# A change to a kernel

A Trainium2 kernel in raw Bass. Each change is traced through the code before it is run; then its result is given, and at the end why.

## The inputs

From the reference program:

~~~python
D_MODEL = 2048
BATCH = 1
SEQ = 256
DEPTH = 1
CTX_LEN = 256
GRID_W = 64
ATTN_HEADS = 8
ATTN_HEAD_DIM = 64
ATTN_VALUE_DIM = 2 * ATTN_HEAD_DIM
ATTN_WIDTH = ATTN_HEADS * ATTN_VALUE_DIM
QK_WIDTH = 2 * ATTN_HEADS * ATTN_HEAD_DIM
ROPE_THETA = 10000.0
Q_BLOCK = 128
POOL_WINDOWS = (2, 4, 8, 16)
POOL_GROUPS = len(POOL_WINDOWS)
POOL_WIDTH = D_MODEL // 2
POOL_GROUP_DIM = POOL_WIDTH // POOL_GROUPS
N_BRANCHES = 2
D_FF = 4 * D_MODEL
EPS = 1e-6
Q_OFF = 0
K_OFF = Q_OFF + QK_WIDTH
V_OFF = K_OFF + QK_WIDTH
P_OFF = V_OFF + ATTN_WIDTH
G_OFF = P_OFF + POOL_WIDTH
IN_WIDTH = G_OFF + N_BRANCHES * D_MODEL
DEPTH_2 = 2
N_MIXERS = 3
HEAD_DIM = 64
ROPE_DIM = HEAD_DIM // 4
ROPE_THETA_2 = 500000.0
NORM_EPS = 1e-5
A_HEADS = D_MODEL // HEAD_DIM
A_KV_HEADS = A_HEADS // 8
A_GROUP = A_HEADS // A_KV_HEADS
A_WIDTH = A_HEADS * HEAD_DIM
A_KV_WIDTH = A_KV_HEADS * HEAD_DIM
A_IN = 2 * A_WIDTH + 2 * A_KV_WIDTH
A_WINDOW = 128
A_QBLOCK = 128
B_HEADS = D_MODEL // HEAD_DIM
def setup_inputs(seed=0):
    out = dict(first_inputs(seed))
    for name, value in second_inputs(seed + 1).items():
        if name != "x":
            out[name + "_2"] = value
    return out
def setup_inputs(seed=0):
    import zlib
    import numpy as np
    out = dict(_drawn_inputs(seed))
    spreads = {}
    factors = {'q_norm_w': 4.414,
     'k_norm_w': 3.638,
     'lambda_q1': 8.0,
     'lambda_q2': 3.935,
     'norm_w_2': 8.0,
     'final_norm_w_2': 2.784,
     'a_sinks_2': 8.0,
     'b_cmp_k_pos_2': 8.0,
     'b_cmp_k_w1_2': 3.632,
     'b_cmp_k_w2_2': 3.637,
     'b_cmp_v_pos_2': 6.603}
    for name, (base, spread) in spreads.items():
        noise = np.random.default_rng([zlib.crc32(name.encode()), seed]).standard_normal(out[name].shape)
        drawn = base * np.exp(spread * noise) if base else spread * noise
        out[name] = __import__('jax').numpy.asarray(drawn.astype(out[name].dtype))
    for name, factor in factors.items():
        out[name] = (out[name] * factor).astype(out[name].dtype)
    return out
~~~

## The kernel

This version passes the check below. Parts that the changes do not touch are left out, as marked.

~~~python
from contextlib import ExitStack
import concourse.bass as bass
import concourse.mybir as mybir
import numpy as np
F32, F32R, I32 = mybir.dt.float32, mybir.dt.float32r, mybir.dt.int32
ACT = mybir.ActivationFunctionType
ALU = mybir.AluOpType
AX = mybir.AxisListType
P = 128
D = 2048
KT = D // P
NW = 512
UK = 4
L = 256
T = L // P
# ... lines 16 to 19 left out
HD = 64
# ... lines 21 to 29 left out
UNIT, GROUP = {}, {}
# ... lines 31 to 39 left out
FRONT_PRODUCTS = [(b, rows) for b, (name, _) in enumerate(FRONT) for rows in range(2 if name in "kv" else 1)]
# ... lines 41 to 64 left out
BUILD = {}
_b = 0
for _name, _nb in BUILDS:
    BUILD[_name] = _b
# ... lines 69 to 83 left out
def plus(base, step, i):
    return base if i is None else base + step * i
def dit_kernel(nc, a, out):
    ctx = ExitStack()
    sb = lambda n, s, d=F32: ctx.enter_context(nc.sbuf_tensor(n, s, d))
    sem = lambda n: ctx.enter_context(nc.semaphore(n))
    v3 = lambda ap, n: ap.rearrange("p (t n) -> p t n", n=n)
    raw = sb("raw", [P, 4, UK, NW])
    whi = sb("whi", [P, 2, UK, NW], F32R)
    wlo = sb("wlo", [P, 2, UK, NW], F32R)
    xhi = sb("xhi", [P, KT, L], F32R)
    xlo = sb("xlo", [P, KT, L], F32R)
    with nc.sbuf_tensor("hhi", [P, 8, L], F32R) as hhi, nc.sbuf_tensor("hlo", [P, 8, L], F32R) as hlo:
        pass
    qkv = sb("qkv", [P, 10240])
    with nc.sbuf_tensor("front", [P, 8192], F32), nc.sbuf_tensor("ghi", [P, KT, L], F32R) as ghi, \
            nc.sbuf_tensor("glo", [P, KT, L], F32R) as glo:
        pass
    with nc.sbuf_tensor("front2", [P, 12288], F32), nc.sbuf_tensor("chi", [P, 4, L], F32R) as chi, \
            nc.sbuf_tensor("clo", [P, 4, L], F32R) as clo:
        pass
    arena = sb("arena", [P, 16384])
    res, rows, big = arena[:, 0:4096], arena[:, 4096:8192], arena[:, 8192:16384]
# ... lines 107 to 143 left out
    band = rows[:, 2048:4096].rearrange("p (s g n) -> p s g n", s=2, g=4)
# ... lines 145 to 147 left out
    prob = v3(rows[:, 0:1024], NW)
    probT = rows[:, 1792:2304]
    slab2 = v3(rows[:, 3072:3840], P)
    slab = v3(rows[:, 1024:1792], P)
    slabT = rows[:, 2304:3072]
    orow, osq = v3(rows[:, 3840:4096], VD), sb("osq", [P, VD])[:, :]
# ... lines 154 to 157 left out
    mix_tile = lambda kt: 2 * (kt // 4) + kt % 2 + 8 * (kt % 4 // 2)
    ga_b, gm_b = qkv[:, 4096:6144], qkv[:, 6144:8192]
    gate_sum = (qkv[:, 8192:8704], qkv[:, 8832:9344])
    hid = v3(rows[:, 0:2048], W1)
# ... lines 162 to 180 left out
    ATTN["a"].update(
        qT=queries_of(qT_a), kT=(kT_a, kT_a), gate=qkv[:, 6144:7168], half=4 * [qkv[:, 7168:8192]], norm=qkv[:, 9216:9472],
        norm_w=qkv[:, 7168:7424].rearrange("p (t n) -> p t n", t=T),
        prob=[rows[:, 1040 * n:1040 * (n + 1)] for n in range(2)], probT=(rows[:, 2080:3104], qkv[:, 8192:9216]),
        o=8 * [rows[:, 3104:3616]], v=lambda g, u, k: kv_a[:, k, 256 + g * HD:256 + (g + 1) * HD],
        masks=(causal[:, 0:P], windowed))
    half_b = [big[:, 3072:4096]] + [qT_b[:, 1024 * n:1024 * (n + 1)] for n in range(3)]
    ATTN["b"].update(
        qT=queries_of(qT_b), kT=(kTs, kTw), gate=qkv[:, 9216:10240], half=half_b, norm=tab[:, 384:640],
        norm_w=z2[:, 0, 0:256].rearrange("p (t n) -> p t n", t=T),
        prob=[rows[:, 1024 * n:1024 * (n + 1)] for n in range(2)], probT=(rows[:, 2048:3072], rows[:, 3072:4096]),
# ... lines 192 to 196 left out
    w1c = v3(rows, 256)
# ... lines 198 to 205 left out
    acc = ctx.enter_context(nc.psum_tensor("acc", [P, 4, NW], F32))
# ... lines 207 to 211 left out
    hi_ready, lo_ready = sem("hi_ready"), sem("lo_ready")
# ... lines 213 to 215 left out
    hi_rounded, xt_ready = sem("hi_rounded"), sem("xt_ready")
# ... lines 217 to 253 left out
    def front_destination(p):
        b, rows = FRONT_PRODUCTS[p % 12]
        name, j = FRONT[b]
        return front_out[name, rows][:, :, j * NW:(j + 1) * NW]
    def front_done(eng, p):
        (quarter, n) = divmod(p, 12)
        b, rows = FRONT_PRODUCTS[n]
        if FRONT[b][0] in "kv" and rows == 0:
# ... lines 262 to 265 left out
    def chained(eng, signal):
        count = [0, 0]
        def link(ins, i=None):
            count[0] += 1
            ins.then_inc(signal, 1)
            eng.wait_ge(signal, plus(count[0], count[1], i))
        def looped(per, turns):
            count[1] = per
            start = count[0]
            def end():
                assert count[0] - start == per, (count[0] - start, per)
                count[0], count[1] = start + per * turns, 0
# ... lines 278 to 281 left out
    def _(sp):
        count = {"load": 0, "plain": 0, "mod": 0, "sum": 0}
        def load(kind, src, narrow=False):
# ... lines 285 to 287 left out
            if n >= 4:
                before = LOADS[0:n - 3]
                if before[-1] == "plain":
                    sp.wait_ge(lo_ready, 2 * before.count("plain"))
# ... lines 292 to 357 left out
        for t, half, through, n in ((0, 0, final_act, 1), (0, 1, final_act, 2), (1, 0, final_dve, 1), (1, 1, final_act, 3)):
            cols = slice(half * W1, (half + 1) * W1)
# ... lines 360 to 363 left out
    def _(pool):
# ... lines 365 to 385 left out
        def root_of_output(n, i=None):
            pool.wait_ge(mean_ready, plus(n + 1, 3, i))
            pool.tensor_tensor(rstd_o, mean_o, neghalf[:, 0:1], ALU.pow).then_inc(rstd_ready, 1)
        def root(n, width, i=None, per=0, first=0):
            pool.wait_ge(mean_ready, plus(n + 1, per, i))
            at = slice(first, first + width)
            pool.tensor_tensor(rstd[:, at], mean[:, at], neghalf[:, 0:width], ALU.pow).then_inc(rstd_ready, 1)
        root(RMS["rows"], 2)
# ... lines 394 to 398 left out
        pool.wait_ge(turned, BUILD["mix"])
# ... lines 400 to 417 left out
        for t in range(T):
            root(RMS["mlp"] + t, 1, first=t)
        pool.wait_ge(xt_ready, BUILD["hidden"])
# ... lines 421 to 452 left out
    def _(act):
# ... lines 454 to 456 left out
        def split_halves(first, n, i=None, per=0, loads=0):
            loads = loads or per
            for k, half in ((h // 2, h % 2) for h in range(first, first + n)):
                if k < UNITS:
                    n = LOAD_OF_UNIT[k]
                    if half == 0:
                        act.wait_ge(raw_in[n % 4], plus(16 * (n // 4 + 1), 4 * loads, i))
                    if k >= 2:
                        act.wait_ge(units_used, plus(2 * k - 3 + half, 2 * per, i))
                    on = slice(half * UK // 2, (half + 1) * UK // 2)
                    act.activation(whi[:, k % 2, on], raw[:, n % 4, on], ACT.Copy).then_inc(hi_ready, 1)
        def split(u, n, i=None, per=0, loads=0):
            split_halves(2 * u, 2 * n, i, per, loads)
        def group_done(last, i=None, per=0):
            act.wait_ge(units_used, plus(2 * last + 2, 2 * per, i))
        def banks(g):
            return acc[:, 2 * (g % 2):2 * (g % 2) + 2, :]
        def build(g, k, dst, scale=None, shift=None, i=None, per=0):
            bank = turn[:, g % 2, :]
            act.wait_ge(turned, plus(g + 1, per, i))
            out2 = dst[:, k:k + 2, :].rearrange("p k n -> p (k n)")
            if scale is None:
                act.activation(out2, bank, ACT.Copy).then_inc(hi_rounded, 1)
            elif shift is None:
                for n in range(2):
                    ins = act.activation(dst[:, k + n, :], bank[:, n * L:(n + 1) * L], ACT.Copy, scale=scale(k + n))
                ins.then_inc(hi_rounded, 1)
            else:
                if g % 8 >= 2:
                    act.wait_ge(xt_ready, g - 1)
# ... lines 487 to 490 left out
                act.activation(out2, mtmp[:, g % 2, :], ACT.Copy).then_inc(hi_rounded, 1)
# ... lines 492 to 512 left out
        def front_build(n):
            quarter, rows, pair = n // 4, n // 2 % 2, n % 2
            scale, shift = ((scale_x, shift_x), (scale_ctx, shift_ctx))[rows]
            dst = (xhi[:, 4 * quarter + 2 * pair:4 * quarter + 2 * pair + 2, :], chi[:, 2 * pair:2 * pair + 2, :])[rows]
            act.wait_ge(turned, n + 1)
            act.wait_ge(cond_ready, quarter + 1)
            if n >= 2:
                act.wait_ge(xt_ready, n - 1)
            if rows:
                act.wait_ge(units_used, 16 * quarter)
            for c in range(2):
                kt = 4 * quarter + 2 * pair + c
                ins = act.activation(mtmp[:, n % 2, c * L:(c + 1) * L], turn[:, n % 2, c * L:(c + 1) * L], ACT.Identity,
                                     scale=scale[:, kt:kt + 1], bias=shift[:, kt:kt + 1])
            link(ins)
            act.activation(dst.rearrange("p k n -> p (k n)"), mtmp[:, n % 2, :], ACT.Copy).then_inc(hi_rounded, 1)
# ... lines 529 to 572 left out
        u0, g0 = UNIT["att"], GROUP["att"]
        def copy_pool(g):
            act.wait_ge(y_done, g + 1)
            for d in range(2):
                ins = act.activation(dT[:, 2 * g + d, :], acc[:, 3, d * L:(d + 1) * L], ACT.Copy,
# ... lines 578 to 590 left out
        for h in range(HEADS1):
            act.wait_ge(slab_turned, 1 + (h + 1))
            act.activation(slabT, aux_flat[:, 0:768], ACT.Copy).then_inc(slabT_ready, 1)
            def exponentials(t):
                act.wait_ge(max1, plus(t + 1, T, h))
# ... lines 596 to 599 left out
            def copy_probs(t):
                act.wait_ge(attn_turned, plus(t + 1, T, h))
                act.activation(probT, aux[:, 0, :], ACT.Copy).then_inc(attnT_ready, 1)
            def copy_output(t):
                act.wait_ge(head_out, plus(t + 1, T, h))
                act.activation(orow[:, t, :], acc[:, 2, 0:VD], ACT.Copy).then_inc(head_sq, 1)
# ... lines 606 to 628 left out
        def build_mix(i):
            for g in (2 * i, 2 * i + 1):
                build(BUILD["mix"] + g, mix_tile(2 * g), ghi, lambda k: 0.5)
        u0 = UNIT["up"]
# ... lines 633 to 637 left out
        def squares(n, group, junk, tiles=range(T)):
            cols = slice(n * NW, (n + 1) * NW)
            for t in tiles:
                if len(tiles) == 1 and t == 0:
                    act.wait_ge(first_rows_added, 1 if group < GROUP["mlp"] else 2)
# ... lines 643 to 646 left out
        def build_rows(g, t, k, dst):
            act.wait_ge(turned, BUILD["mlp"] + g + 1)
            if g >= 2:
                act.wait_ge(xt_ready, BUILD["mlp"] + g - 1)
# ... lines 651 to 655 left out
            act.activation(dst[:, k:k + 4, t * P:(t + 1) * P], v3(mtmp[:, g % 2, :], P), ACT.Copy).then_inc(hi_rounded, 1)
# ... lines 657 to 663 left out
        u0 = 2 * UNIT["mlp"]
# ... lines 665 to 673 left out
        for g in range(4, 8):
            build(BUILD["mlp"] + g, 2 * g, xhi, lambda k: scale_x[:, k:k + 1], lambda k: shift_x[:, k:k + 1])
            if g < 6:
                split_halves(u0 + g, 1)
        def quarter(e, u0, b0, loads=16):
# ... lines 679 to 681 left out
            def hidden(g):
                build(b0 + g, 2 * g, hhi, i=e, per=4)
# ... lines 684 to 693 left out
            for n in range(4):
                split(u0 + 10 + 2 * n, 1, e, 16, loads)
                if e is None and n:
                    for g in (2 * n - 2, 2 * n - 1):
                        build(BUILD["a"] + g, 2 * g, xhi, norm_a)
                split(u0 + 11 + 2 * n, 1, e, 16, loads)
            if e is not None:
# ... lines 701 to 710 left out
        with act.Fori(0, 4) as e:
            quarter(e, UNIT["mlp"], BUILD["hidden"], loads=20)
        with act.Fori(0, 3) as e:
            quarter(e, UNIT["mlp"] + 4 * 16, BUILD["hidden"] + 4 * 4)
        quarter(None, UNIT["mlp"] + 7 * 16, BUILD["hidden"] + 7 * 4)
# ... lines 716 to 721 left out
        u0 = UNIT["a_in"]
        for g in range(5):
            if g == 0:
                split(u0 + 2, 1)
                for n in (6, 7):
                    build(BUILD["a"] + n, 2 * n, xhi, norm_a)
# ... lines 728 to 741 left out
        def attention(name):
# ... lines 743 to 766 left out
            def gate_tanhs(g):
                act.wait_ge(acc_freed, GROUP[at["z"]] + g + 1)
                act.wait_ge(taken, r0 + 2 * g)
                act.activation(at["gate"], at["half"][g], ACT.Tanh).then_inc(gate_tanh, 1)
# ... lines 771 to 796 left out
        for i in range(3, 16):
            split(UNIT["a_out"] + i + 2, 1)
            for g in NEXT_ROWS.get(i, ()):
                build(BUILD["b"] + g, 2 * g, xhi, norm_b)
        u0, g0 = UNIT["b_att"], GROUP["b_att"]
        for n in range(4):
            if n == 0:
                split(u0 + 2, 1)
                for g in (6, 7):
                    build(BUILD["b"] + g, 2 * g, xhi, norm_b)
# ... lines 807 to 813 left out
            if n < 3:
                scaled(kv6[:, :, n * NW:(n + 1) * NW], banks(g0 + n), ACT.Copy, norm).then_inc(acc_freed, 1)
            else:
                act.activation(gT, banks(g0 + 3)[:, 0, 0:L], ACT.Copy).then_inc(gT_ready, 1)
# ... lines 818 to 846 left out
        for u in range(16):
            split(u0 + 13 + u + 2, 1)
            if u == 0:
                act.wait_ge(gates_turned, 1)
                scaled(gate_b, v3(banks(g0 + 3)[:, 1, 0:L], P)[:, :, 0:B_GATES], ACT.Sigmoid, norm).then_inc(acc_freed, 1)
            if u in STEPS:
                step(*STEPS[u])
            if u % 4 == 3:
                group_done(u0 + 13 + u)
                scaled(q2[:, :, u // 4 * NW:(u // 4 + 1) * NW], banks(g0 + u // 4), ACT.Copy, norm_q).then_inc(acc_freed, 1)
# ... lines 857 to 861 left out
        for t in range(T):
# ... lines 863 to 865 left out
            for half in range(t, 2):
                part = rows3[:, t, half * W1:(half + 1) * W1]
                act.activation(part, part, ACT.Copy, scale=rstd[:, t:t + 1]).then_inc(final_act, 1)
    @block.vector
    def _(dve):
# ... lines 871 to 873 left out
        def split_halves(first, n, i=None, per=0):
            for k, half in ((h // 2, h % 2) for h in range(first, first + n)):
                if k < UNITS:
                    on = slice(half * UK // 2, (half + 1) * UK // 2)
                    dve.wait_ge(hi_ready, plus(2 * k + 1 + half, 2 * per, i))
                    dve.tensor_tensor(wlo[:, k % 2, on], raw[:, LOAD_OF_UNIT[k] % 4, on], whi[:, k % 2, on].bitcast(F32), ALU.subtract)\
                       .then_inc(lo_ready, 1)
        def split(u, n, i=None, per=0):
            split_halves(2 * u, 2 * n, i, per)
        def group_done(last, i=None, per=0):
            dve.wait_ge(units_used, plus(2 * last + 2, 2 * per, i))
        def banks(g):
            return acc[:, 2 * (g % 2):2 * (g % 2) + 2, :]
        def build(g, k, hi, lo, scale=None, shift=False, i=None, per=0):
            dve.wait_ge(hi_rounded, plus(g + 1, per, i))
            bank = turn[:, g % 2, :]
            flat = lambda x: x[:, k:k + 2, :].rearrange("p k n -> p (k n)")
            if shift:
                dve.tensor_tensor(flat(lo), mtmp[:, g % 2, :], flat(hi).bitcast(F32), ALU.subtract).then_inc(xt_ready, 1)
            elif scale is None:
                dve.tensor_tensor(flat(lo), bank, flat(hi).bitcast(F32), ALU.subtract).then_inc(xt_ready, 1)
            else:
                for n in range(2):
                    ins = dve.scalar_tensor_tensor(lo[:, k + n, :], bank[:, n * L:(n + 1) * L], scale(k + n),
                                                   hi[:, k + n, :].bitcast(F32), ALU.mult, ALU.subtract)
                ins.then_inc(xt_ready, 1)
# ... lines 900 to 912 left out
        def first_norm(t0):
            dve.wait_ge(rstd_ready, t0 // T + 1)
            for i in range(t0, t0 + T):
                part = arena[:, i * D:(i + 1) * D]
                dve.tensor_scalar(part, part, rstd[:, i:i + 1], None, ALU.mult).then_inc(normed, 1)
# ... lines 918 to 935 left out
        def front_build(n):
            to = 2 * (n % 2) + (0 if n // 2 % 2 else 4 * (n // 4))
            hi, lo = (chi, clo) if n // 2 % 2 else (xhi, xlo)
            dve.wait_ge(hi_rounded, n + 1)
            flat = lambda x: x[:, to:to + 2, :].rearrange("p k n -> p (k n)")
            dve.tensor_tensor(flat(lo), mtmp[:, n % 2, :], flat(hi).bitcast(F32), ALU.subtract).then_inc(xt_ready, 1)
# ... lines 942 to 946 left out
        def tables():
# ... lines 948 to 967 left out
            for part in (6.28125, 0.0019350051879882812, 3.0199159819567e-07):
                link(dve.scalar_tensor_tensor(ang, angk, -part, ang, ALU.mult, ALU.add))
# ... lines 970 to 993 left out
        def sum_rows(total, c, k, tiles, i=None):
            n = LOAD_OF_SUM[c]
            if tiles[0] == 0:
                dve.wait_ge(raw_in[n % 4], plus(16 * (n // 4 + 1), 80, i))
            for kk in tiles:
                kt = UK * k + kk
                x = cflat[:, 2 * kt:2 * kt + 1]
                if kt == 0:
                    ins = dve.tensor_scalar(total, raw[:, n % 4, kk], x, None, ALU.mult)
                else:
                    ins = dve.scalar_tensor_tensor(total, raw[:, n % 4, kk], x, total, ALU.mult, ALU.add)
                if kk < UK - 1:
                    link(ins, i)
            if tiles[-1] == UK - 1:
                ins.then_inc(cond_summed, 1)
                dve.wait_ge(cond_summed, plus(c + 1, 4, i))
        norm_summed = 0
        def sum_for_norm(count):
            for c in range(norm_summed, norm_summed + count):
                if c >= 8 and c % 4 == 0:
                    dve.wait_ge(norm_columns, c // 4 - 1)
                sum_rows(norm_sums[c // 4], SUM["norm"] + c, c % 4, range(UK))
# ... lines 1016 to 1058 left out
        u0 = UNIT["att"]
# ... lines 1060 to 1063 left out
        def head(h, i, last=False):
            def maximum(t):
                dve.wait_ge(scores1, plus(t + 1, T, h))
                link(dve.tensor_reduce(lam[:, 0:2], turn[:, :, :], AX.X, ALU.max), i)
                dve.tensor_scalar(lam[:, 0:2], lam[:, 0:2], -(HD ** -0.5), None, ALU.mult).then_inc(max1, 1)
            def probabilities(t):
                dve.wait_ge(exp1, 1 + (plus(t + 1, T, h)))
# ... lines 1071 to 1074 left out
            def output(t):
                root = RMS["att1"] + (2 if last else 3) + t
                dve.wait_ge(head_sq, 1 + (plus(t + 1, T, h)))
# ... lines 1078 to 1080 left out
                dve.wait_ge(rstd_ready, plus(root, 3, h))
# ... lines 1082 to 1086 left out
            if not last:
                dve.wait_ge(slab_turned, 1 + plus(1, 1, h))
# ... lines 1089 to 1093 left out
            if not last:
                prepare(h + 1, i, plus(RMS["att1"] + 2, 3, h))
# ... lines 1096 to 1117 left out
        def add_condition(b):
# ... lines 1119 to 1121 left out
            part = (ga_b, gm_b)[b // 4][:, (b % 4) * NW:(b % 4 + 1) * NW]
            dve.tensor_tensor(part, aux[:, 1 if b < 4 else b % 2, :], part, ALU.add).then_inc(modcol_taken, 1)
        def build_mix(i):
            for g in (2 * i, 2 * i + 1):
                build(BUILD["mix"] + g, mix_tile(2 * g), ghi, glo, lambda k: 0.5)
        def split_and_sum(u, c):
            for half in range(2):
                sum_rows(gate_sum[c // 4 % 2], SUM["gates"] + c, c % 4, (2 * half, 2 * half + 1))
                split_halves(2 * u + half, 1)
        for i in range(4):
# ... lines 1132 to 1134 left out
            def gated_sum(n, dst):
                for t in range(T):
                    ins = dve.scalar_tensor_tensor(dst[:, t, :], gates[:, t, ga[n]], 1.0, acc[:, 2 * n + t, :], ALU.add, ALU.mult)
# ... lines 1138 to 1180 left out
        def norm_rows(t, n):
            part = slice(n * NW, (n + 1) * NW)
            dve.wait_ge(rstd_ready, RMS["mlp"] + t + 1)
            dve.tensor_scalar(rows3[:, t, part], res3[:, t, part], rstd[:, t:t + 1], None, ALU.mult).then_inc(normed, 1)
        def build_rows(g, t, k):
            tok = slice(t * P, (t + 1) * P)
            dve.wait_ge(hi_rounded, BUILD["mlp"] + g + 1)
            dve.tensor_tensor(xlo[:, k:k + 4, tok], v3(mtmp[:, g % 2, :], P), xhi[:, k:k + 4, tok].bitcast(F32), ALU.subtract)\
               .then_inc(xt_ready, 1)
# ... lines 1190 to 1194 left out
        split_halves(2 * UNIT["mlp"], 1)
# ... lines 1196 to 1200 left out
        split_halves(2 * UNIT["mlp"] + 1, 1)
        mean_of_blocks(1, 4 + 4 * T, EPS1)
        split_halves(2 * UNIT["mlp"] + 2, 1)
# ... lines 1204 to 1206 left out
        split_halves(2 * UNIT["mlp"] + 3, 1)
# ... lines 1208 to 1211 left out
        for g in range(4, 8):
            build(BUILD["mlp"] + g, 2 * g, xhi, xlo, shift=True)
            if g < 6:
                split_halves(2 * UNIT["mlp"] + g, 1)
        norm_a = lambda k: cols2[:, V_NORM_A + k:V_NORM_A + k + 1]
        norm_b = lambda k: cols2[:, V_NORM_B + k:V_NORM_B + k + 1]
        def quarter(e, u0, g0, b0, s0, last=False, conditions=False):
            def split_with_condition(u, k):
                for half in range(2):
                    split_halves(2 * u + half, 1, e, 16)
                    if conditions:
                        sum_rows(cond_sum[:, bass.ds(e * NW, NW)], SUM["mlp"] + k, k, (2 * half, 2 * half + 1), e)
            def square(n):
                dve.wait_ge(acc_freed, plus(g0 + n + 1, 6, e))
                part = hid[:, :, n * NW:(n + 1) * NW]
                dve.tensor_tensor(part, part, part, ALU.mult).then_inc(squared, 1)
            def hidden(g):
                build(b0 + g, 2 * g, hhi, hlo, i=e, per=4)
# ... lines 1230 to 1247 left out
            for n in range(4):
# ... lines 1249 to 1252 left out
                if last and n:
                    for g in (2 * n - 2, 2 * n - 1):
                        build(BUILD["a"] + g, 2 * g, xhi, xlo, norm_a)
# ... lines 1256 to 1258 left out
                part = yacc[:, :, cols]
                if n == 0:
                    dve.wait_ge(zeroed, 1)
                dve.tensor_tensor(part, banks(n), part, ALU.add).then_inc(acc_freed, 1)
                if last:
                    dve.wait_ge(modcol_taken, 1 + CONDITIONS1 + 8)
                    dve.wait_ge(acc_freed, g0 + 2 + n + 1)
                    link(dve.tensor_tensor(part, part, bc(gm_b[:, cols].unsqueeze(1), [P, T, NW]), ALU.mult))
                    dve.tensor_tensor(res3[:, :, cols], res3[:, :, cols], part, ALU.add).then_inc(res_done, 1)
# ... lines 1268 to 1276 left out
        with dve.Fori(0, 4) as e:
            end = looped(12, 4)
            quarter(e, UNIT["mlp"], GROUP["mlp"], BUILD["hidden"], 0, conditions=True)
            end()
        with dve.Fori(0, 3) as e:
            quarter(e, UNIT["mlp"] + 4 * 16, GROUP["mlp"] + 4 * 6, BUILD["hidden"] + 4 * 4, 8)
        quarter(None, UNIT["mlp"] + 7 * 16, GROUP["mlp"] + 7 * 6, BUILD["hidden"] + 7 * 4, 14, last=True)
        split(UNIT["a_in"] + 2, 1)
        for g in (6, 7):
            build(BUILD["a"] + g, 2 * g, xhi, xlo, norm_a)
# ... lines 1287 to 1319 left out
        def attention(name):
# ... lines 1321 to 1325 left out
            def half_gate(g):
                group_done(UNIT[at["z"]] + 4 * g + 3)
                dve.wait_ge(norm_copied, z0 // KVG + 1)
                dve.tensor_tensor(v3(at["half"][g], L), acc[:, 2:4, :].rearrange("p b (c n) -> p (b c) n", c=2),
                                  bc(at["norm"].unsqueeze(1), [P, 4, L]), ALU.mult).then_inc(acc_freed, 1)
            def gate(g):
                dve.wait_ge(gate_tanh, z0 + g + 1)
                link(dve.scalar_tensor_tensor(at["gate"], at["gate"], 1.0, at["half"][g], ALU.add, ALU.mult))
            def maxima(q):
# ... lines 1335 to 1342 left out
                for c in range(2):
                    for u in range(2):
                        k = 2 * c + u
                        h = g * HG + 4 * i + 2 * u + c
                        dve.tensor_tensor_reduce(out=prob[:, c, u, :], in0=acc[:, c, u * keys:(u + 1) * keys], in1=at["masks"][t],
# ... lines 1348 to 1376 left out
            def outputs_low(n):
                g, t = divmod(n, T)
                tiles, tok = slice(4 * g, 4 * g + 4), slice(t * P, (t + 1) * P)
                dve.wait_ge(o_hi, r0 + n + 1)
                dve.tensor_tensor(glo[:, tiles, tok], v3(at["o"][n], P), ghi[:, tiles, tok].bitcast(F32), ALU.subtract)                   .then_inc(gated, 1)
# ... lines 1382 to 1432 left out
        def add_output(name, n, tiles=slice(0, T)):
            part = res3[:, tiles, n * NW:(n + 1) * NW]
            return dve.tensor_tensor(part, banks(GROUP[name] + n)[:, tiles], part, ALU.add)
        dve.wait_ge(masks_in, 16)
        attention("a")
        for i in range(3, 16):
            split(UNIT["a_out"] + i + 2, 1)
            for g in NEXT_ROWS.get(i, ()):
                build(BUILD["b"] + g, 2 * g, xhi, xlo, norm_b)
# ... lines 1442 to 1445 left out
        for g in (6, 7):
            build(BUILD["b"] + g, 2 * g, xhi, xlo, norm_b)
# ... lines 1448 to 1453 left out
        def step(kind, n):
            if kind == "turn" and n in ("b_kc", "b_vc"):
# ... lines 1456 to 1458 left out
                for half in range(2):
                    on = slice(half * HD, (half + 1) * HD)
                    kc = kcT[on, :].rearrange("p (g c m two) -> p two m g c", g=KVG, c=16, two=2)[:, half]
# ... lines 1462 to 1510 left out
            else:
                group_done(UNIT["b_out"] + 15)
                add_output("b_out", 3, slice(1, 2)).then_inc(acc_freed, 1)
                dve.wait_ge(acc_freed, GROUP["b_out"] + 4)
            dve.tensor_tensor(rows3[:, t, cols], res3[:, t, cols], fin_w[:, cols], ALU.mult).then_inc(weighted, 1)
            mean_of_blocks(t, 4 + 10 * T + t - 1, EPS2)
        dve.wait_ge(weighted, 2)
        dve.wait_ge(rstd_ready, RMS["final"] + 2)
        dve.tensor_scalar(rows3[:, 1, 0:W1], rows3[:, 1, 0:W1], rstd[:, 1:2], None, ALU.mult).then_inc(final_dve, 1)
    @block.tensor
    def _(pe):
# ... lines 1522 to 1541 stand in the diff
            for t in range(T):
                for k, tiles in ((2, (0, 1, 2, 3)), (3, (0, 1)), (3, (2, 3))):
                    if between is not None and (t, k, tiles[0]) == (T - 1, 3, 2):
                        between()
                    mm = multiply(u + k - 2, k, 4, bank0, 0, hi, lo, tiles=tiles, tile=tile, rows=(t,), used=t == T - 1)
                if t == 0:
                    mm.then_inc(first_rows_done, 1)
        def product(u0, g, k_units, k_first=0, hi=xhi, lo=xlo, built=None, i=None, per=0, g_count=0, g_per=0):
# ... lines 1550 to 1558 stand in the diff
            for kk in range(UK):
                kt = UK * k + kk
                mm = pe.matmul(bank[32 * kk:32 * (kk + 1), :], cflat[:, 2 * kt:2 * kt + 32], raw[:, n % 4, kk],
                               start=k == 0, stop=k == 3, tile_position=(0, 32 * kk))
            mm.then_inc(cond_used, 1)
        def front_condition(c):
            if c % 4 == 0:
                pe.wait_ge(modrow_ready, c // 4)
            condition(c, c % 4, aux[:, 0, :])
        def front_columns(m):
            pe.wait_ge(modrow_ready, m + 1)
            pe.wait_ge(modcol_taken, 1 + m)
# ... lines 1571 to 1580 left out
        def front_rows(n):
            quarter, src, pair = n // 4, (res3, rows3)[n // 2 % 2], n % 2
            if n >= 2:
                pe.wait_ge(xt_ready, n - 1)
            for k in range(2):
                for t in range(T):
                    kt = 4 * quarter + 2 * pair + k
                    mm = pe.transpose(turn[:, n % 2, k * L + t * P:k * L + (t + 1) * P], src[:, t, kt * P:(kt + 1) * P], ident[:, :])
            mm.then_inc(turned, 1)
        def turn_rows(name, src, pairs=range(8), i=None, per=0, ready=None):
            for g in pairs:
                n = (BUILD[name] if name in BUILD else name) + g
                if ready is not None:
                    ready(g)
                if n >= 2:
                    pe.wait_ge(xt_ready, plus(n - 1, per, i))
                for k in range(2):
                    for t in range(T):
                        mm = pe.transpose(turn[:, n % 2, k * L + t * P:k * L + (t + 1) * P],
# ... lines 1600 to 1612 stand in the diff
                        turn_rows(build, src, (4 + kk,), ready=ready)
        def turned_groups(name, count, build, src):
            first_group(name, build, src)
            product(UNIT[name] + 4, GROUP[name] + 1, 4, built=built(build), g_count=GROUP[name] + 1)
            groups(name, count // 2 - 1, first=2, build=build)
        def groups(name, turns, first=0, build=None):
            with pe.Fori(0, turns) as i:
                for n in range(2):
                    product(UNIT[name] + 4 * (first + n), GROUP[name] + first + n, 4, built=built(build), i=i, per=8,
                            g_count=GROUP[name] + first + n, g_per=2)
        pe.wait_ge(c_in, 48)
        pe.transpose(aux[:, 0, 0:32], c_rows, ident[0:32, 0:32]).then_inc(setup_turned, 1)
# ... lines 1625 to 1640 left out
        for p, (quarter, (b, rows)) in enumerate((q, x) for q in range(4) for x in FRONT_PRODUCTS):
# ... lines 1642 to 1644 left out
            for part in range(2):
                pe.wait_ge(xt_ready, 4 * quarter + 2 * rows + part + 1)
                hi, lo, k_first = (chi, clo, 0) if rows else (xhi, xlo, 4 * quarter)
                mm = multiply(u, 0, 1, 2 * (p % 2), k_first, hi, lo, tiles=(2 * part, 2 * part + 1), used=rows == shared)
            if shared and rows == 0:
# ... lines 1650 to 1655 left out
            if rows == 0 and (quarter, b) in SUM_COLUMNS:
                norm_column(SUM_COLUMNS[quarter, b], columns)
            if quarter < 3:
                if (b, rows) == (6, 0):
# ... lines 1660 to 1662 left out
                if rows == shared:
# ... lines 1664 to 1669 left out
            elif rows == shared and b in (3, 4):
                pe.wait_ge(pool_in, 16)
                pe.wait_ge(acc_freed, 12 * quarter + 2)
                for n in range(2 * (b - 3), 2 * (b - 3) + 2):
                    if n >= 2:
                        pe.wait_ge(pooled_copied, n - 1)
                    else:
                        pe.wait_ge(xt_ready, BUILD["mix"])
# ... lines 1678 to 1684 left out
        u0, g0 = UNIT["att"], GROUP["att"]
# ... lines 1686 to 1692 left out
        def pool_product(g):
            if g == 0:
                pe.wait_ge(pool_in, 32)
                pe.wait_ge(acc_freed, g0)
            else:
                pe.wait_ge(y_ready, g)
            for d in range(2):
                for c in range(2):
                    mm = pe.matmul(acc[:, 3, d * L:(d + 1) * L], poolw[:, g, c, d * P:(d + 1) * P], dT[:, 2 * g + c, :],
                                   start=c == 0, stop=c == 1)
            mm.then_inc(y_done, 1)
        for h in range(HEADS1):
            def fill(k):
                if k == 0:
                    pe.wait_ge(acc_freed, g0 + h - (h == 0))
                multiply(u0 + k, k, 4, 0, i=h, per=4)
            def scores(t):
                pe.wait_ge(exp1, 1 + (plus(t, T, h)))
# ... lines 1711 to 1714 left out
            def turn_probs(t):
                pe.wait_ge(attn1, plus(t + 1, T, h))
# ... lines 1717 to 1719 left out
            def output(t):
                pe.wait_ge(attnT_ready, plus(t + 1, T, h))
                pe.wait_ge(head_sq, 1 + plus(t, T, h))
                if h and t == 0:
                    pe.wait_ge(headT_ready, h)
                for k in range(4):
                    mm = pe.matmul(acc[:, 2, 0:VD], probT[:, k * P:(k + 1) * P], v1[:, k, h * VD:(h + 1) * VD],
# ... lines 1727 to 1750 left out
        u0, g0 = UNIT["up"], GROUP["up"]
# ... lines 1752 to 1756 left out
        def turn_mix(i):
            pe.wait_ge(acc_freed, GROUP["up"] + 2 * i + 2)
            turn_rows("mix", rows3, (2 * i, 2 * i + 1))
        for i in range(4):
            for k in range(4):
                if k % 2 == 0:
                    pe.wait_ge(acc_freed, g0 + 2 * i + k // 2 - 1)
                if i == 0:
                    pe.wait_ge(up_ready, 2 * k + 2)
                multiply(u0 + 4 * i + k, k % 2, 2, 2 * (k // 2), 8 * (k // 2))
                if i > 0 and k == 1:
                    turn_mix(i - 1)
                if i == 0 and k == 0:
                    turn_head(HEADS1 - 1)
                if (i, k) == (3, 0):
                    sum_rows(0)
        u0, g0 = UNIT["wo"], GROUP["wo"]
        for n in range(4):
# ... lines 1775 to 1781 stand in the diff
                if k == 3 and n == 0 or k == 1 and n > 1:
                    sum_rows(max(n, 1))
        def turn_tiles(g, t, k):
            pe.wait_ge(normed, 4 + 4 * t + k // 4 + 1)
            pe.wait_ge(xt_ready, BUILD["mlp"] + g - 1)
            for n in range(4):
                mm = pe.transpose(turn[:, g % 2, n * P:(n + 1) * P], rows3[:, t, (k + n) * P:(k + n + 1) * P], ident[:, :])
            mm.then_inc(turned, 1)
# ... lines 1790 to 1818 stand in the diff
            def hidden(pairs):
                turn_rows(b0, hid, pairs, i=e, per=4,
                          ready=lambda g: pe.wait_ge(squared, plus(s0 + g // 2 + 1, 2, e)))
            if first:
                first_columns()
            else:
                product(u0, 0, 4, built=built("mlp"), i=e, per=16, g_count=g0, g_per=6)
            pe.wait_ge(acc_freed, plus(g0, 6, e))
            for k in range(4):
                multiply(u0 + 4 + k, k, 4, 2, i=e, per=16)
                if last and k in (0, 3):
                    for b in (4, 5) if k == 0 else (6, 7):
                        sum_rows(b)
# ... lines 1832 to 1844 stand in the diff
                    for tiles in ((0, 1), (2, 3)):
                        multiply(u0 + 8 + 2 * n + k, k, 2, 2 * (n % 2), 0, hhi, hlo, e, 16, tiles=tiles)
                        if last and k == 1 and tiles[0] == 0:
                            turn_rows("a", res3, (2 * n - 2, 2 * n - 1), ready=lambda g: pe.wait_ge(res_done, g // 2 + 1))
        quarter(None, u0, g0, BUILD["hidden"], 0, first=True)
        with pe.Fori(1, 7) as e:
            quarter(e, u0, g0, BUILD["hidden"], 0)
        quarter(None, u0 + 7 * 16, g0 + 7 * 6, BUILD["hidden"] + 7 * 4, 14, last=True)
        def turn_blocks(name, src):
            pe.wait_ge(flat_copied, FLAT[name])
            for n in range(8):
                mm = pe.transpose(turn_flat[:, n * P:(n + 1) * P], src(n), ident[:, :])
            mm.then_inc(flat_turned, 1)
        def turn_keys(name, n):
            pe.wait_ge(dup_ready, n)
            turn_blocks(name, lambda n: kdup[:, n % T, n // T, :])
        def turn_queries(layer, g):
            pe.wait_ge(q_roped, ATTN[layer]["group0"] + g + 1)
            turn_blocks(f"{layer}_q{g}", lambda n: q2[:, n // 4, g * NW + n % 4 * P:g * NW + (n % 4 + 1) * P])
        def turn_norm(n, at):
            pe.wait_ge(norm_set, n + 1)
            for t in range(T):
                mm = pe.matmul(aux[:, 1, t * P:(t + 1) * P], at["norm_w"][:, t, :], ident[:, :], start=True, stop=True)
            mm.then_inc(norm_turned, 1)
        u0, g0 = UNIT["a_in"], GROUP["a_in"]
# ... lines 1870 to 1879 stand in the diff
                    turn_norm(0, ATTN["a"])
                if g >= 2 and k == 2:
                    turn_queries("a", g - 2)
        def multiply_gate(u, k, tiles):
            for kk in tiles:
                if kk % 2 == 0:
                    pe.wait_ge(hi_ready, 2 * u + 1 + kk // 2)
                kt = UK * k + kk
                w_hi, w_lo = whi[:, u % 2, kk], wlo[:, u % 2, kk]
                for w, x in ((w_hi, xhi), (w_hi, xlo), (w_lo, xhi)):
                    if w is w_lo and kk % 2 == 0:
                        pe.wait_ge(lo_ready, 2 * u + 1 + kk // 2)
                    for c in range(4):
                        mm = pe.matmul(acc[:, 2 + c // 2, c % 2 * L:(c % 2 + 1) * L], w[:, c * P:(c + 1) * P], x[:, kt, :],
                                       start=kt == 0 and c % 2 == 0 and w is w_hi and x is xhi,
                                       stop=kt == KT - 1 and w is w_lo, skip_group_check=True)
                if kk % 2 == 1:
                    mm.then_inc(units_used, 1)
        def multiply_out(name, i, tiles=range(UK)):
            n, k = OUT_ORDER[i]
            multiply(UNIT[name] + i, k, 4, 2 * ((GROUP[name] + n) % 2), 0, ghi, glo, tiles=tiles)
        def attention(name):
# ... lines 1902 to 1904 left out
            def fill(half):
                u, part = divmod(half, 2)
                tiles = (0, 1) if part == 0 else (2, 3)
                if u < 16:
                    if u % 4 == 0 and part == 0:
                        pe.wait_ge(acc_freed, GROUP[at["z"]] + u // 4 - (u == 0))
                    multiply_gate(UNIT[at["z"]] + u, u % 4, tiles)
                else:
                    if u == 16 and part == 0:
                        pe.wait_ge(acc_freed, GROUP[at["out"]])
                    pe.wait_ge(gated, r0 + 2 * (u - 16) + 2)
                    multiply_out(at["out"], u - 16, tiles)
            def scores(q):
# ... lines 1918 to 1924 left out
                for u in range(2):
                    j = 2 * i + u if name == "a" else i
                    for c in range(2):
                        on = slice(c * HD, (c + 1) * HD)
                        mm = pe.matmul(acc[:, c, u * keys:(u + 1) * keys], at["qT"][on, g, t, j, :],
# ... lines 1930 to 1943 left out
            def outputs(q):
# ... lines 1945 to 1953 left out
                for k in range(t + 1):
                    for u in range(2 if name == "b" else 1):
# ... lines 1956 to 1959 left out
                        for c in range(2):
                            mm = pe.matmul(aux[c * HD:(c + 1) * HD, n % 2, to:to + w], at["v"](g, u, k),
                                           pT[:, 512 * c + o:512 * c + o + w], start=i == k == u == 0, stop=k == t,
                                           tile_position=(0, c * HD), skip_group_check=True)
# ... lines 1964 to 1976 left out
            def compressed_outputs(n):
                pe.wait_ge(cmp_pT_ready, n + 1)
                pe.wait_ge(v_wide_ready, n // T + 1)
                for j in range(4):
                    mm = pe.matmul(aux[:, n % 2, j * P:(j + 1) * P], v_wide[:, j * P:(j + 1) * P], cmp_pT, start=False, stop=True,
                                   skip_group_check=True)
# ... lines 1983 to 1996 left out
            for q in range(ns):
# ... lines 1998 to 2001 left out
                for half in range(at["halves"]):
                    fill(4 + at["halves"] * q + half)
# ... lines 2004 to 2020 left out
                pe.wait_ge(gated, ATTN[name[0]]["round0"] + ROUNDS)
            if k == 0 and n >= 2:
                pe.wait_ge(acc_freed, GROUP[name] + n - 1)
            multiply_out(name, i)
        attention("a")
        through = lambda g: pe.wait_ge(acc_freed, GROUP["a_out"] + g // 2 + 1)
        for i in range(3, 16):
            output("a_out", i)
            if i in NEXT_ROWS:
                turn_rows("b", res3, NEXT_ROWS[i], ready=through)
        u0, g1 = UNIT["b_att"], GROUP["b_att"]
# ... lines 2032 to 2041 stand in the diff
        gates_bank = 2 * ((g0 + 3) % 2)
        u = u0 + 12
        for kt in range(KT):
            if kt % 8 == 0:
                pe.wait_ge(lo_ready, 2 * u + 1 + kt // 8)
            cols = slice(kt % 4 * P, (kt % 4 + 1) * P)
            for n, (w, x) in enumerate(((whi, xhi), (wlo, xhi), (whi, xlo))):
                mm = pe.matmul(acc[:, gates_bank, 0:L], w[:, u % 2, kt // 4, cols], x[:, kt, :], start=kt == 0 and n == 0,
                               stop=kt == KT - 1 and n == 2, skip_group_check=True)
            if kt % 8 == 7:
                mm.then_inc(units_used, 1)
# ... lines 2053 to 2086 left out
        pe.wait_ge(xt_ready, BUILD["b"] + 8)
        pe.wait_ge(zeroed, 3)
        for u in range(16):
            if u % 4 == 0:
                pe.wait_ge(acc_freed, g0 + 4 + u // 4 - 1)
            multiply(u0 + 13 + u, u % 4, 4, 2 * ((g0 + u // 4) % 2))
            if u == 0:
                pe.wait_ge(gT_ready, 1)
                for t in range(T):
                    mm = pe.transpose(acc[:, gates_bank + 1, t * P:(t + 1) * P], gT[:, t * P:(t + 1) * P], ident[:, :])
# ... lines 2097 to 2104 left out
def shape_constants():
# ... lines 2106 to 2111 left out
    for g, w in enumerate((2, 4, 8, 16)):
        for t in range(L):
            lo, hi = max(t - w // 2, 0), min(t + w - w // 2, L)
            band[lo:hi, g, t] = 1.0 / (hi - lo)
            band[t, g, t] -= 1
    band = band.reshape(T, P, 4, L).transpose(1, 0, 2, 3)
    half = HD // 2
    inv = (f(10000.0) ** (-np.arange(0, half, 2, dtype=f) / f(half))).astype(f)
    tok = np.arange(L)
    cos, sin = np.ones((6, P, HD), f), np.zeros((6, P, HD), f)
    for n, pos in enumerate((tok // 64, tok % 64)):
        ang = pos.astype(f)[:, None] * inv[None, :]
        c, s = np.cos(ang).reshape(T, P, 16), np.sin(ang).reshape(T, P, 16)
        for tiles in (slice(0, 2), slice(2, 4)):
            cos[tiles, :, n * 32:n * 32 + 16] = cos[tiles, :, n * 32 + 16:n * 32 + 32] = c
            sin[tiles, :, n * 32:n * 32 + 16], sin[tiles, :, n * 32 + 16:n * 32 + 32] = -s, s
# ... lines 2128 to 2168 left out
~~~

## The check

Each version is built for the chip and then run in the instruction-level simulator with its race detector on. The run must end, and the outputs must be finite and agree with the reference within bounds. A version can fail by a data race, a semaphore race, a deadlock, NaN or inf, wrong values, a read of memory that it has not written, or a refusal by the build. The simulator fills memory that was never written with NaN and refuses most reads of bytes that still belong to an earlier tile.

## Change 1, to the kernel above

~~~diff
--- before.py
+++ after.py
@@ -1522,20 +1522,28 @@
         for signal, n in ((modcol_ready, 1), (slab_turned, 1)):
             pe.sem_inc(signal, n)
         def multiply(u, k, k_units, bank0, k_first=0, hi=xhi, lo=xlo, i=None, per=0, tiles=range(UK), used=True, tile=lambda kt: kt,
-                     rows=range(T)):
-            for kk in tiles:
-                if kk % 2 == 0:
-                    pe.wait_ge(hi_ready, plus(2 * u + 1 + kk // 2, 2 * per, i))
-                kt = k_first + UK * k + kk
-                w_hi, w_lo = whi[:, u % 2, kk], wlo[:, u % 2, kk]
-                for x, w in ((hi, w_hi), (lo, w_hi), (hi, w_lo)):
-                    if w is w_lo and kk % 2 == 0:
-                        pe.wait_ge(lo_ready, plus(2 * u + 1 + kk // 2, 2 * per, i))
-                    for t in rows:
-                        mm = pe.matmul(acc[:, bank0 + t, :], x[:, tile(kt), t * P:(t + 1) * P], w,
-                                       start=kt == k_first and x is hi and w is w_hi,
-                                       stop=kt == k_first + UK * k_units - 1 and w is w_lo, skip_group_check=True)
-                if kk % 2 == 1 and used:
+                     rows=range(T), rounded=None):
+            for half in range(2):
+                pair = [kk for kk in tiles if kk // 2 == half]
+                if not pair:
+                    continue
+                if pair[0] % 2 == 0:
+                    pe.wait_ge(hi_ready, plus(2 * u + 1 + half, 2 * per, i))
+                if rounded is not None:
+                    pe.wait_ge(hi_rounded, rounded)
+                for x, w in ((hi, whi), (lo, whi), (hi, wlo)):
+                    if w is wlo and pair[0] % 2 == 0:
+                        pe.wait_ge(lo_ready, plus(2 * u + 1 + half, 2 * per, i))
+                    if x is lo and rounded is not None:
+                        pe.wait_ge(xt_ready, rounded)
+                        rounded = None
+                    for kk in pair:
+                        kt = k_first + UK * k + kk
+                        for t in rows:
+                            mm = pe.matmul(acc[:, bank0 + t, :], x[:, tile(kt), t * P:(t + 1) * P], w[:, u % 2, kk],
+                                           start=kt == k_first and x is hi and w is whi,
+                                           stop=kt == k_first + UK * k_units - 1 and w is wlo, skip_group_check=True)
+                if pair[-1] % 2 == 1 and used:
                     mm.then_inc(units_used, 1)
             return mm
         def last_units(u, bank0, hi, lo, tile=lambda kt: kt, between=None):
@@ -1550,9 +1558,7 @@
             if g_count >= 2:
                 pe.wait_ge(acc_freed, plus(g_count - 1, g_per, i))
             for k in range(k_units):
-                if built is not None:
-                    built(k)
-                multiply(u0 + k, k, k_units, 2 * (g % 2), k_first, hi, lo, i, per)
+                multiply(u0 + k, k, k_units, 2 * (g % 2), k_first, hi, lo, i, per, rounded=None if built is None else built(k))
         def condition(c, k, bank):
             n = LOAD_OF_COND[c]
             pe.wait_ge(raw_in[n % 4], 16 * (n // 4 + 1))
@@ -1600,13 +1606,13 @@
                                           src[:, t, (2 * g + k) * P:(2 * g + k + 1) * P], ident[:, :])
                 mm.then_inc(turned, 1)
         def built(name, i=None, per=0):
-            return lambda k: pe.wait_ge(xt_ready, plus(BUILD[name] + 2 * k + 2, per, i))
+            return lambda k: plus(BUILD[name] + 2 * k + 2, per, i)
         def first_group(name, build, src, hi=xhi, lo=xlo, ready=None):
             g = GROUP[name]
             turn_rows(build, src, range(4), ready=ready)
             pe.wait_ge(acc_freed, g - 1)
             for k in range(4):
-                built(build)(k)
+                pe.wait_ge(xt_ready, built(build)(k))
                 for kk in range(UK):
                     multiply(UNIT[name] + k, k, 4, 2 * (g % 2), 0, hi, lo, tiles=(kk,))
                     if k == 0:
@@ -1775,7 +1781,7 @@
             pe.wait_ge(acc_freed, g0 + n - 1)
             for k in range(4 if n < 3 else 2):
                 if n == 0:
-                    built("mix")(k)
+                    pe.wait_ge(xt_ready, built("mix")(k))
                 multiply(u0 + 4 * n + k, k, 4, 2 * ((g0 + n) % 2), 0, ghi, glo, tile=mix_tile)
                 if n == 0 and k == 0:
                     turn_mix(3)
@@ -1790,29 +1796,25 @@
         last_units(u0 + 14, 2 * ((g0 + 3) % 2), ghi, glo, mix_tile, between=lambda: turn_tiles(0, 0, 0))
         u0, g0 = UNIT["mlp"], GROUP["mlp"]
         def first_columns():
-            def part(t, k, tiles):
-                multiply(u0 + k, k, 4, 2 * (g0 % 2), tiles=tiles, rows=(t,), used=t == 1)
+            def part(t, k, tiles, rounded=None):
+                multiply(u0 + k, k, 4, 2 * (g0 % 2), tiles=tiles, rows=(t,), used=t == 1, rounded=rounded)
             def turn_pair(g):
                 turn_rows("mlp", rows3, (g,), ready=lambda g: pe.wait_ge(normed, 8 + g // 2 + 1))
             turn_tiles(1, 0, 4)
             pe.wait_ge(acc_freed, g0 - 1)
-            pe.wait_ge(xt_ready, BUILD["mlp"] + 1)
-            part(0, 0, range(UK))
+            part(0, 0, range(UK), BUILD["mlp"] + 1)
             turn_tiles(2, 1, 0)
-            pe.wait_ge(xt_ready, BUILD["mlp"] + 2)
-            part(0, 1, (0, 1))
+            part(0, 1, (0, 1), BUILD["mlp"] + 2)
             turn_tiles(3, 1, 4)
             part(0, 1, (2, 3))
             for k in range(2):
-                pe.wait_ge(xt_ready, BUILD["mlp"] + 3 + k)
                 for n in range(2):
-                    part(1, k, (2 * n, 2 * n + 1))
+                    part(1, k, (2 * n, 2 * n + 1), BUILD["mlp"] + 3 + k if n == 0 else None)
                     if (k, n) != (1, 0):
                         turn_pair(4 + k + n)
             for k in (2, 3):
-                built("mlp")(k)
                 for n in range(2):
-                    multiply(u0 + k, k, 4, 2 * (g0 % 2), tiles=(2 * n, 2 * n + 1))
+                    multiply(u0 + k, k, 4, 2 * (g0 % 2), tiles=(2 * n, 2 * n + 1), rounded=built("mlp")(k) if n == 0 else None)
                     if (k, n) == (2, 0):
                         turn_pair(7)
         def quarter(e, u0, g0, b0, s0, first=False, last=False):
@@ -1832,13 +1834,11 @@
                 if k in (1, 2):
                     hidden((k - 1,))
             pe.wait_ge(acc_freed, plus(g0 + 1, 6, e))
-            pe.wait_ge(xt_ready, plus(b0 + 2, 4, e))
             for tiles in ((0, 1, 2), (3,)):
-                multiply(u0 + 8, 0, 2, 0, 0, hhi, hlo, e, 16, tiles=tiles)
+                multiply(u0 + 8, 0, 2, 0, 0, hhi, hlo, e, 16, tiles=tiles, rounded=plus(b0 + 2, 4, e) if tiles[0] == 0 else None)
                 if tiles[0] == 0:
                     hidden((2, 3))
-            pe.wait_ge(xt_ready, plus(b0 + 4, 4, e))
-            multiply(u0 + 9, 1, 2, 0, 0, hhi, hlo, e, 16)
+            multiply(u0 + 9, 1, 2, 0, 0, hhi, hlo, e, 16, rounded=plus(b0 + 4, 4, e))
             for n in range(1, 4):
                 pe.wait_ge(acc_freed, plus(g0 + 1 + n, 6, e))
                 for k in range(2):
@@ -1870,10 +1870,8 @@
         for g in range(5):
             pe.wait_ge(acc_freed, g0 + g - 1)
             for k in range(4):
-                if g == 0:
-                    built("a")(k)
-                multiply(u0 + 4 * g + k, k, 4, 2 * (g % 2))
-                if g == 0 and k == 0:
+                multiply(u0 + 4 * g + k, k, 4, 2 * (g % 2), rounded=built("a")(k) if g == 0 else None)
+                if g == 0 and k == 1:
                     turn_rows("a", res3, (6, 7), ready=lambda g: pe.wait_ge(res_done, 4))
                 if g == 1 and k == 2:
                     turn_keys("a_k", 1)
@@ -2032,10 +2030,8 @@
         for n in range(3):
             pe.wait_ge(acc_freed, g1 + n - 1)
             for k in range(4):
-                if n == 0:
-                    built("b")(k)
-                multiply(u0 + 4 * n + k, k, 4, 2 * ((g1 + n) % 2))
-                if n == 0 and k == 0:
+                multiply(u0 + 4 * n + k, k, 4, 2 * ((g1 + n) % 2), rounded=built("b")(k) if n == 0 else None)
+                if n == 0 and k == 1:
                     turn_rows("b", res3, (6, 7), ready=through)
         g0 = g1
         pe.wait_ge(acc_freed, g0 + 2)
~~~

### Trace

1. The diff, in order.
 - `multiply`: loops by half of a unit, runs the three products over both tiles of the half, and takes `rounded`, a count awaited on `hi_rounded` and then on `xt_ready`. It touches `whi`, `wlo`, x hi/lo, `acc`, `hi_ready`, `lo_ready`, `units_used`.
 - `product`: passes `built(k)` as `rounded`.
 - `built`: returns a number. `first_group` and the "wo" loop put `pe.wait_ge(xt_ready, ...)` around it.
 - `first_columns`: the `xt_ready` waits become `rounded`.
 - `quarter`: the two waits for `hhi`/`hlo` become `rounded`.
 - "a_in" and "b_att": waits become `rounded`, and the turn of pairs 6 and 7 moves from after k == 0 to after k == 1.

2. `multiply` with the tile sets in use.
 - `range(4)`: half 0 has pair [0, 1], half 1 has [2, 3]. Each half waits `hi_ready` at 2u+1+half, then `lo_ready` at the same count, and increments `units_used` once. That makes two per unit, as before.
 - `(0, 1, 2)`: half 0 increments. Half 1 has pair [2], which waits for both halves' signals, and `pair[-1] % 2` is 0, so there is no increment. The following `(3,)` has `pair[0] % 2 == 1`, so no wait, and increments once.
 - `(kk,)` in `first_group`: 0 waits, 1 increments, 2 waits, 3 increments.
 - `(2, 3)`: half 0 is empty and skipped.
 No count shifts, and `mm` is always bound.

3. Do the accumulation flags survive the new order? For kt = k_first, hi with whi starts each bank `bank0 + t`. With pair [0, 1], tile 0 for t = 0 and 1 comes first with start, then tile 1 without it, then the lo and wlo products. Start occurs once per bank and before every other write there. `stop` is on kt last with wlo; that is tile 3 in the last pass of half 1, still the final matmul per bank. The Trainium skill's PSUM page says a first_mm clears the bits of a whole bank, so a later start would lose sums; none exists. With `rows=(t,)` each row has its own bank. The tests `w is whi` and `x is lo` now compare whole tensors, which are the same objects in the tuple. The sum only changes order in fp32.

4. Can `units_used` release a buffer too early? The increment sits on the last matmul of the half, a wlo one. All matmuls reading that half's whi and wlo were issued before it, and the Trainium skill's TensorE page has matmuls complete in program order. ACT overwrites unit k half 0 at `units_used >= 2 * k - 3`, for example 1 for k = 2: half 0 of unit 0 used. The overwrite is of that very half. DVE follows through `hi_ready`. Closed.

5. Does `hi_rounded` at value N mean what `xt_ready` at N meant for the hi tiles? ACT's `build` increments `hi_rounded` once per pair on the activation that writes the hi tiles (on the second, n = 1, in the scaled form, after the first on the same engine's strict queue). DVE's `build` waits `hi_rounded` at g+1 and then increments `xt_ready` once, so the two counts share their indexing. `build_rows` and `front_build` do likewise. Every visible increment of `hi_rounded` is ACT's and of `xt_ready` DVE's, so one engine supplies each wait. In the scaled form the first activation has no increment of its own; the queue is in order and the second's completion carries it, as DVE's read of `hi` already relies on.

6. Is a lo tile read before its write? For pass `(lo, whi)` the code does `pe.wait_ge(xt_ready, rounded)` before the first lo matmul, in the first non-empty half; then `rounded = None`. Half 1 is later on the queue. The third pass reads hi only. The `(3,)` and n == 1 calls pass no count but follow a call that did. Closed.

7. Does early release disturb the turn banks or `mtmp`? The hi pass writes `acc`, never `turn`. `turn_rows` keeps `pe.wait_ge(xt_ready, n - 1)` and `turn_tiles` keeps its wait. DVE may still be reading `turn` while PE writes `acc`; these are different banks.

8. `first_columns` counts: `part(0, 0)` takes BUILD+1 (g = 0), `part(0, 1, (0, 1))` BUILD+2, `part(1, 0)` BUILD+3, `part(1, 1)` BUILD+4. k = 2 gives BUILD+6 and k = 3 gives BUILD+8. Pair 7 is turned after (2, 0), before k = 3 needs 8. Same numbers as the removed waits.

9. `quarter` in the loop: `rounded` is b0+2+4e, then b0+4+4e. `hidden((2, 3))` sits between them, after tiles 0 to 2, so the second count can be met. In `product` the "mlp" count has no loop term, as before; the build is complete by then. `groups` with `build=None` would fail at `BUILD[None]` both before and after, at the first `built(k)`.

10. Moved turn in "a_in": can PE reach it? k = 0 needs BUILD+2 and k = 1 needs BUILD+4. ACT's last quarter builds pairs 0 to 5 for n = 1 to 3, and splits `u0 + 11 + 2n` = 17 for n = 3, which is unit a_in+1. So k = 1 needs nothing from pairs 6, 7. ACT then runs `split(u0 + 2, 1)`, waiting for `units_used` of unit a_in, given by k = 0, and waits in `build` for `turned`, which PE gives after k = 1. k = 2 needs BUILD+6 and unit a_in+2, both earlier in ACT's order; k = 3 needs BUILD+8, after the turn. DVE has `split(UNIT["a_in"] + 2, 1)` and then the same builds. No cycle.

11. Does the later turn read changed rows? `res3` is next written in the out projection, far later on. In "b_att" the loop `for i in range(3, 16)` splits a_out+17 = b_att+1 ahead, then ACT does `split(u0 + 2, 1)` and builds 6, 7. `through` needs `acc_freed` at a_out+4, DVE's work. The same argument holds.

12. Could left-out lines still call `built(...)(k)` as a wait? The printed callers are all converted; the rest is unseen and not guessed at.

13. The riskiest new access is the hi pass reading `xhi`/`hhi` before `xt_ready`; `pe.wait_ge(hi_rounded, rounded)` closes it, and the lo pass has its own wait. The moved turns leave no cycle. The forecast is a pass.

Verdict before the run: it passes the check (chance of passing: 90 in 100).

### Result

The version passed the check. It also gave the right result on a Trainium2 chip.

## Why change 1 passed

A near version failed with a data race:

~~~text
RaceCondition: Single-core race (core 0)
READ(glo) without proper synchronization with prior op WRITE(glo) which is DVE instruction #715, but this READ is only synchronized with DVE instructions through #714.
Prior Instruction I-4974 : DVE TensorScalarPtr wait:S[hi_rounded]>=23 out=[dt.float32r@glo_set+1536:[[4096, 128], [1, 256]]] in=[dt.float32@turn_set:[[1024, 128], [1, 256]], 0.5, dt.float32@ghi_set+1536:[[4096, 128], [1, 256]]] op0=AluOpType.mult reverse0=False op1=AluOpType.subtract reverse1=False apply_transpose=False is_tensor_scalar_addr=False is_scalar_tensor_tensor=True is_tensor_tensor_scan=False negate_second_output=False 
[cut]
~~~

From that version to this one:

~~~diff
--- before.py
+++ after.py
@@ -1782,5 +1782,5 @@
             for k in range(4 if n < 3 else 2):
                 if n == 0:
-                    built("mix")(k)
+                    pe.wait_ge(xt_ready, built("mix")(k))
                 multiply(u0 + 4 * n + k, k, 4, 2 * ((g0 + n) % 2), 0, ghi, glo, tile=mix_tile)
                 if n == 0 and k == 0:
~~~

`built` used to return a lambda that itself issued the wait; after change 1 it only returns a number: `return lambda k: plus(BUILD[name] + 2 * k + 2, per, i)`. Every caller that relied on the side effect must now use that number. The "wo" loop does not pass `rounded` to `multiply`. The `turn_rows` waits inside `turn_mix` reach `xt_ready` only up to `BUILD["mix"] + 6`, which covers pairs 0 to 5, so for k == 3, which reads pairs 6 and 7, the only guard on the `glo` tiles of pair 6 is the outer line, here `pe.wait_ge(xt_ready, built("mix")(k))`.

The near version kept the bare `built("mix")(k)` there. That statement computes a count and drops it, so no wait is issued. The message shows the result: a READ of `glo` synchronized with DVE only through #714, while DVE instruction #715, the `TensorScalarPtr` with 0.5 that waits `S[hi_rounded]>=23`, writes `glo_set+1536`. That is the `scalar_tensor_tensor` in DVE's `build` for "mix", writing tile 6 (1536 / 256). The reader is likely the lo-pass matmul of the "wo" loop; the cut message does not name it.

Elsewhere the number is used: `first_group` wraps it in a wait, and the other printed callers hand it to `multiply`, which waits `hi_rounded` before the hi pass and `xt_ready` before the first lo matmul. The rule comes from the code and the message: a cross-engine read needs a wait covering the write.

The trace in hindsight. The forecast was right. Step 1 lists the "wo" wrapper and step 12 says "The printed callers are all converted"; that conversion is what the near version lacked, though no step says a bare call would now wait for nothing. Steps 5 and 6 close the split wait.

Step 9 is right that `groups` with `build=None` would fail at the first `built(k)`, before and after: `built(name)` only makes the lambda and `BUILD[name]` is read when it is called. No printed call runs `groups` without a build. Step 12 rested on left-out lines. The result settles its doubt, and the doubt about a cycle from the moved turns in steps 10 and 11.

To carry over. When a helper that issued a wait is changed to return the count, check each call site for a bare call whose value is dropped, above all where the following `multiply` gets no `rounded`.
